# A change to a kernel

A Trainium2 kernel in raw Bass. Each change is traced through the code before it is run; then its result is given, and at the end why.

## The inputs

From the reference program:

~~~python
D_MODEL = 1024
BATCH = 1
SEQ = 512
DEPTH = 2
SSM_WIDTH = D_MODEL // 2
SSM_GROUP = 16
SSM_GROUPS = SSM_WIDTH // SSM_GROUP
SSM_STATE = 64
SSM_DT_MIN = 1e-3
SSM_DT_MAX = 1e-1
RET_HEADS = 4
RET_QK_DIM = D_MODEL // 16
RET_V_DIM = 2 * RET_QK_DIM
RET_QK_WIDTH = RET_HEADS * RET_QK_DIM
RET_V_WIDTH = RET_HEADS * RET_V_DIM
RET_CHUNK = 128
RET_THETA = 10000.0
ATT_HEADS = 8
ATT_HEAD_DIM = 64
ATT_WIDTH = ATT_HEADS * ATT_HEAD_DIM
MOBA_BLOCK = 256
MOBA_TOPK = 3
ATT_Q_CHUNK = 128
ROPE_THETA = 500000.0
ROPE_DIM = ATT_HEAD_DIM // 4
N_BRANCH = 3
FFN_HIDDEN = 2816
CONV_WIDTH = 3
NORM_EPS = 1e-6
NEG_INF = -1e30
IN_SPLITS = [SSM_WIDTH, RET_QK_WIDTH, RET_QK_WIDTH, RET_V_WIDTH, RET_V_WIDTH,
             ATT_WIDTH, ATT_WIDTH, ATT_WIDTH, N_BRANCH * D_MODEL]
N_IN = sum(IN_SPLITS)
kernel_name = "hybrid_s5_retention_moba_convffn"
~~~

The reference program's inputs, by name, type and shape:

~~~text
x: float32 [1, 512, 1024]
norm1_g: float32 [2, 1024]
w_in: float32 [2, 1024, 6656]
ssm_lambda_re: float32 [2, 32, 64]
ssm_lambda_im: float32 [2, 32, 64]
ssm_log_dt: float32 [2, 32]
ssm_b_re: float32 [2, 32, 64, 16]
ssm_b_im: float32 [2, 32, 64, 16]
ssm_c_re: float32 [2, 32, 16, 64]
ssm_c_im: float32 [2, 32, 16, 64]
ssm_d: float32 [2, 512]
ssm_w_glu: float32 [2, 512, 512]
ret_gn_g: float32 [2, 512]
attn_qn_g: float32 [2, 64]
attn_kn_g: float32 [2, 64]
w_br_ssm: float32 [2, 512, 1024]
w_br_ret: float32 [2, 512, 1024]
w_br_att: float32 [2, 512, 1024]
w_o: float32 [2, 1024, 1024]
norm2_g: float32 [2, 1024]
ffn_w_up: float32 [2, 1024, 5632]
ffn_conv_w: float32 [2, 3, 5632]
ffn_conv_b: float32 [2, 5632]
ffn_w_down: float32 [2, 2816, 1024]
~~~

## The kernel

This version passes the check below. Parts that the changes do not touch are left out, as marked.

~~~python
from contextlib import ExitStack
import numpy as np
import concourse.bass as bass
from concourse import mybir
F32 = mybir.dt.float32
F32R = mybir.dt.float32r
ALU = mybir.AluOpType
ACT = mybir.ActivationFunctionType
AX_X = mybir.AxisListType.X
P = 128
EPS = 1e-6
MASKED = -1e30
DEPTH = 2
D = 1024
L = 512
DK = D // P
SSM_W = 512
SSM_H = 16
SSM_P = 64
ST = SSM_W // SSM_H * SSM_P // P
CH = 2 * SSM_H
# ... lines 22 to 27 left out
TT = L // P
SLAB = 1024
RAW = 2
RING = 4
N_PROJ = 28
SEGS = (8, 8, FT - 16)
STREAM = []
def _stream(kind, n, kt, mt):
    first = len(STREAM)
    STREAM.extend([(kind, kt, mt)] * n)
# ... lines 38 to 44 stand in the diff
S_GR2 = _stream("gate", 4, DK, 1)
S_BR2 = _stream("branch", 2, 4, 2)
S_A = len(STREAM)
for _i in range(2):
    _stream("gate", 4, DK, 1)
    _stream("branch", 2, 4, 2)
S_O = _stream("residual", DK, DK, 1)
S_UP0 = _stream("up", 2 * SEGS[0], DK, 1)
S_UP1 = _stream("up", 2 * SEGS[1], DK, 1)
S_DN0 = _stream("residual", DK, SEGS[0], 1)
S_UP2 = _stream("up", 2 * SEGS[2], DK, 1)
# ... lines 56 to 63 stand in the diff
OWNER = ["act" if kind in ("proj", "gate", "glu") else "dve" for kind, _, mt in STREAM for _ in range(mt)]
def evacuated(t):
    return OWNER[t], OWNER[:t + 1].count(OWNER[t])
T_O = tile_of(S_O)
def tile_before(t):
    if t >= T_O + 4:
        return t - 4
    if t >= T_O + 2:
# ... lines 72 to 74 left out
    at, where = 0, {}
# ... lines 76 to 81 left out
U0, QR, KR, VR, GR, QA, KA, VA = 0, 4, 6, 8, 12, 16, 20, 24
# ... lines 83 to 87 left out
N_POINTS = 2 * (N_PROJ - 2)
# ... lines 89 to 91 left out
def point_steps(p):
# ... lines 93 to 109 left out
    a = p - N_POINTS
# ... lines 111 to 118 left out
RING_FILLS = [s for p in range(N_POINTS + 2 * len(P3)) for s in point_steps(p)]
# ... lines 120 to 123 left out
def hybrid_trunk(nc, xT, wslab, par, early, bblk, cblk, cst, outT):
    ctx = ExitStack()
    with ctx:
        def sb(name, shape, dt=F32):
            return ctx.enter_context(nc.sbuf_tensor(name, shape, dt))
        sems = []
        def sem(name):
            s = ctx.enter_context(nc.semaphore(name))
# ... lines 132 to 136 left out
        raw = sb("w_raw", [P, RAW, SLAB])
        wh = sb("w_hi", [P, RING, SLAB], F32R)
        wl = sb("w_lo", [P, RING, SLAB], F32R)
# ... lines 140 to 147 left out
        ident, r_swap, a_swap, ones, centre, blk64, mask = [const(P) for _ in range(7)]
# ... lines 149 to 153 left out
                return er[:, EARLY[name][0]:EARLY[name][1]]
            return pr[:, PAR[name][0]:PAR[name][1]]
        base = nc.sbuf_base
        KB = 1024
        arena = sb("arena", [P, int((2 * N_PROJ + 55) * KB) // 4])
        def at(name, kb, shape, dt=F32):
            return nc.alloc_sbuf_tensor_at(name, shape, dt, offset=base + int(kb * KB))
        W0 = 2 * N_PROJ
# ... lines 162 to 168 stand in the diff
        p2 = at("prod", W0 + 16, [P, 2, L])
        pq = at("prod_back", W0 + 20, [P, 2, L])
        stt = at("states", W0 + 24, [P, 2, L])
        bw = at("b_blocks", W0 + 28, [P, 2, 4, P])
        cw_ = at("c_blocks", W0 + 32, [P, 2, ST, CH])
        ph0 = at("phase_base", W0 + 36, [P, ST, 2, BASE])
        pw = at("powers", W0 + 40, [P, 2, LEVELS, ST])
        sm = at("s5_small", W0 + 41.25, [P, 20, ST])
        sd = at("ret_scores", W0 + 42.5, [P, DIAG[TT]])
        osb = at("ret_out", W0 + 47.5, [P, 2, L])
        rsq = at("ret_sq", W0 + 51.5, [P, L])
        rst = at("ret_stat", W0 + 53.5, [P, 2, 2, TT])
        cini = at("carry", W0 + 41.125, [P, 4])
# ... lines 182 to 184 left out
        gh = at("gelu_hi", W0, [P, 4, L], F32R)
        gl = at("gelu_lo", W0 + 8, [P, 4, L], F32R)
        sg = at("glu_sig", W0 + 49, [P, 2, L])
        ysh = at("ys_hi", 2 * U0, [P, 4, L], F32R)
        ysl = at("ys_lo", 2 * VR, [P, 4, L], F32R)
        merged = at("merged", W0 + 16, [P, DK, L])
        gates = at("gates", W0, [P, 4, L])
        mt = at("merge_tmp", W0 + 8, [P, 2, L])
        pp = at("probs", W0 + 32, [P, TRI[TT]])
        pt = at("probs_t", W0 + 37, [P, TT, L])
        asq = at("attn_sq", W0 + 4, [P, 2, L])
        ams = at("attn_rms", W0 + 54, [P, 2, 2 * AH // 2, TT, 2])
        kwide = at("k_rms_wide", W0 + 45, [P, 2, L])
        gswap = at("swap_gained", W0 + 34, [P, 2, P])
        atmp = at("attn_tmp", W0 + 32, [P, L])
        ast = at("attn_stat", W0 + 54.75, [P, 4, 2])
# ... lines 201 to 207 left out
        pg = ctx.enter_context(nc.psum_tensor("ps_gemm", [P, 2, L], F32))
        pb = ctx.enter_context(nc.psum_tensor("ps_pair", [P, 2, L], F32))
        py = ctx.enter_context(nc.psum_tensor("ps_out", [P, L], F32))
        pr2 = ctx.enter_context(nc.psum_tensor("ps_ring", [P, 2, L], F32))
        po = ctx.enter_context(nc.psum_tensor("ps_out2", [P, L], F32))
        s_x = [ctx.enter_context(nc.semaphore(f"x_loaded{i}")) for i in range(4)]
        s_small = ctx.enter_context(nc.semaphore("small_consts_loaded"))
        s_tables = ctx.enter_context(nc.semaphore("tables_loaded"))
# ... lines 216 to 222 stand in the diff
        s_q0, s_s0 = [ctx.enter_context(nc.semaphore(n)) for n in ("first_sq", "first_ssum")]
        s_par = sem("params_in")
        s_early, s_blk = sem("early_params_in"), sem("blocks_in")
        s_raw = [sem(f"raw_in{i}") for i in range(RAW)]
        s_hi, s_lo = sem("w_hi_done"), sem("w_lo_done")
        s_mm = sem("gemm_done")
        s_ev = {"act": sem("evacuated_by_act"), "dve": sem("evacuated_by_dve")}
        s_sq = [sem("sq_a"), sem("sq_b")]
# ... lines 231 to 243 left out
        s_yf, s_yh, s_yl = sem("ys_full"), sem("ys_hi_s"), sem("ys_lo_s")
# ... lines 245 to 261 left out
        assert nums == list(range(nums[0], nums[-1] + 1)), nums
# ... lines 263 to 268 left out
            if t < T_O:
                return pg[:, t % 2, :]
            i = (t - T_O) % 4
            return (pg[:, i, :] if i < 2 else pb[:, i - 2, :])
        def filled(eng, step, i):
            n = FILL[step, i]
            eng.wait_ge(s_fill, n + 1)
            return pr2[:, n % 2, :]
# ... lines 277 to 298 stand in the diff
                        sp.wait_ge(s_mm, tile_of(S_UP0) + 1)
# ... lines 300 to 323 stand in the diff
                src = zz[:, b, :, :].rearrange("p a t -> p (a t)").rearrange("p (a t) -> p a t", t=CHUNK)
                pool.wait_ge(s_zz, s + 1)
                if s >= 1:
                    pool.wait_ge(s_y, s)
                G.tensor_tensor(stt[:, :, :].rearrange("p a t -> p (a t)").rearrange("p (a t) -> p a t", t=CHUNK), src, C, ALU.mult)
                G.tensor_tensor(pq[:, :, :].rearrange("p a t -> p (a t)").rearrange("p (a t) -> p a t", t=CHUNK), src, S, ALU.mult)
                pool.drain().then_inc(s_bk, 1)
            def s5_back_sums(s):
                G.tensor_tensor(stt[:, 0, :], stt[:, 0, :], pq[:, 1, :], ALU.subtract)
                G.tensor_tensor(stt[:, 1, :], stt[:, 1, :], pq[:, 0, :], ALU.add)
                pool.drain().then_inc(s_st, 1)
            for k in range(DK):
                pool.wait_ge(s_q0, k + 1)
                if k == 0:
                    G.tensor_copy(ssum[:, :], sq[:, 0, :])
# ... lines 339 to 349 stand in the diff
                    if p % 2 == 0:
                        lo(4 + p // 2)
                    if p >= 3 and p % 3 == 0 and p <= 3 * ST:
# ... lines 353 to 359 stand in the diff
                pool.sem_clear(range(nums[0], nums[-1] + 1))
                pool.drain().then_inc(s_go, 1)
                pool.wait_ge(s_ack, ENGINES - 1)
                pool.drain()
                pool.sem_clear(s_go)
                pool.sem_clear(s_ack)
        @block.tensor
        def _(pe):
            T = nc.tensor
            def bank_is_free(t):
                if tile_before(t) is not None:
                    who, count = evacuated(tile_before(t))
# ... lines 372 to 378 stand in the diff
                    t = tile_of(n) + m
                    c = slice(m * P, (m + 1) * P)
                    bank_is_free(t)
                    for k in range(kt):
                        T.matmul(bank_of(t), vh[:, k, c], rh[k], start=(k == 0), stop=False)
                        T.matmul(bank_of(t), vh[:, k, c], rl[k], start=False, stop=False)
                        mm = T.matmul(bank_of(t), vl[:, k, c], rh[k], start=False, stop=(k == kt - 1))
                        if mts == 1 and k == kt // 2 - 1:
                            point(0)
                    mm.then_inc(s_mm, 1)
                    if mts == 2:
                        point(m)
# ... lines 391 to 397 stand in the diff
                    pe.wait_ge(ready, k + 1)
                    for m in range(2):
                        bank = bank_of(tile_of(n) + m)
                        c = slice(k * P, (k + 1) * P)
                        vh, vl = wh[:, (n + m) % RING, c], wl[:, (n + m) % RING, c]
                        T.matmul(bank, vh, rh[k], start=(k == 0), stop=False)
                        T.matmul(bank, vh, rl[k], start=False, stop=False)
                        mm = T.matmul(bank, vl, rh[k], start=False, stop=(k == DK - 1))
# ... lines 406 to 410 left out
            def norm_stat(i):
# ... lines 412 to 414 left out
            def spread(bank, stat):
                for q in range(TT):
                    mm = T.transpose(bank[:, P * q:P * (q + 1)], stat[:, q:q + 1].to_broadcast([P, P]), ident)
                return mm
            def norm_spread(i):
                pe.wait_ge(s_rt[i], 1)
                spread(po, nst[:, 1, :]).then_inc(s_rb[i], 1)
            def s5_in(s):
                t, j = s // 4, s % 4
                r = slice(CH * j, CH * (j + 1))
                pe.wait_ge(s_ev["act"], t + 1)
                if s >= 1:
                    pe.wait_ge(s_rot, s)
                T.matmul(pb[:, 0, :], bw[r, 0, t, :], proj[r, U0 + t, :], start=True, stop=True)
                T.matmul(pb[:, 1, :], bw[r, 1, t, :], proj[r, U0 + t, :], start=True, stop=True).then_inc(s_bu, 1)
# ... lines 430 to 446 left out
            def transposes(bank, first, x, centred=False):
                for i in range(TT):
                    out, block = bank[:, P * i:P * (i + 1)], proj[:, first + (i ^ x), P * i:P * (i + 1)]
                    if centred:
                        mm = T.matmul(out, block, centre, start=True, stop=True)
                    else:
                        mm = T.transpose(out, block, ident)
                return mm
            def ring_steps(p):
                for step, i, _ in point_steps(p):
                    if step == "swap_r":
                        if i == 0:
                            pe.wait_ge(s_ev["act"], KR + 2)
                        mm = T.matmul(claim(step, i), r_swap, proj[:, QR + i, :], start=True, stop=True)
                    if step == "turn_vr":
                        if i == 0:
                            pe.wait_ge(s_ev["act"], VR + 4)
                        mm = transposes(claim(step, i), VR, i, centred=True)
                    if step == "score_r":
# ... lines 466 to 469 left out
                        mm = T.matmul(claim(step, i)[:, P * j:L], proj[r, KR + h // 2, P * j:P * (j + 1)],
                                      proj[r, QR + h // 2, P * j:L], start=True, stop=True)
# ... lines 472 to 485 left out
                    if step == "swap_a":
# ... lines 487 to 489 left out
                        mm = T.matmul(claim(step, i), gswap[:, half, :], proj[:, tile, :], start=True, stop=True)
                    if step == "turn_va":
                        mm = transposes(claim(step, i), VA, i)
                    if step == "turn_p":
# ... lines 494 to 496 left out
                        for j in range(q + 1):
                            mm = T.transpose(bank[:, P * j:P * (j + 1)], pp[:, TRI[q] + P * j:TRI[q] + P * (j + 1)], ident)
                    mm.then_inc(s_fill, 1)
            def ret_out(p):
                g = p - RET0 - 8
                if 1 <= g <= 4 * RH:
# ... lines 503 to 508 left out
                    mm = T.matmul(po[:, P * j:L], proj[:, VR + j, P * h:P * (h + 1)], sd[:, DIAG[j]:DIAG[j + 1]],
# ... lines 510 to 519 left out
            def att_point(p):
                if p < 8 and p % 2 == 1:
# ... lines 522 to 527 left out
                    for q in range(TT):
                        mm = T.transpose(pb[:, i % 2, P * q:P * (q + 1)], kwide[:, i % 2, P * q:P * (q + 1)], ident)
                    mm.then_inc(s_kb, 1)
                v = p - HEAD0
                if 0 <= v < TT * AH:
# ... lines 533 to 540 left out
                    T.matmul(pb[:, v % 2, 0:P * (q + 1)], proj[r, QA + h // 2, P * q:P * (q + 1)],
                             proj[r, KA + h // 2, 0:P * (q + 1)], start=True, stop=True).then_inc(s_sc_, 1)
                ring_steps(N_POINTS + p)
                if v >= 7 and (v - 7) % 4 == 0 and (v - 7) // 4 < AH:
# ... lines 545 to 551 left out
                        pe.wait_ge(s_va2, 4)
                    for j in range(TT):
                        mm = T.matmul(py[b:b + AD, P * j:L], proj[:, VA + j, AD * h:AD * (h + 1)], pt[:, j, P * j:L],
                                      start=(j == 0), stop=(j == TT - 1), tile_position=(0, b))
                    mm.then_inc(s_pv, 1)
            def branch_slabs(first, n, a, point=lambda i, j: None):
                for i in range(n):
                    slab(first + i, a[0], a[1], lambda j: point(i, j))
# ... lines 560 to 565 stand in the diff
                slab_pair(0, *X, s_xl[0])
                for n in range(2, N_PROJ):
                    slab(n, *X, point=lambda i: proj_point(2 * (n - 2) + i))
                for i, n in enumerate(P3):
                    kind = STREAM[n][0]
                    if kind == "gate":
                        a = X
                    elif kind == "glu":
                        a = (tiles(gh), tiles(gl))
                    elif n < S_BR:
                        a = (tiles(ysh), tiles(ysl))
                    else:
                        a = (tiles(yrh), yrl)
                    if n == S_GLU:
                        pe.wait_ge(s_gl, 4)
                    if n == S_BS:
                        pe.wait_ge(s_yl, 4)
# ... lines 583 to 585 left out
                for n in range(S_A, S_O):
                    if n == S_A + 4:
                        pe.wait_ge(s_yal, 4)
                    slab(n, *(X if STREAM[n][0] == "gate" else (tiles(yah), tiles(yal))))
# ... lines 590 to 593 left out
                norm_stat(1)
                norm_spread(1)
                slab_pair(S_UP0, *X, s_xl[1])
                for n in range(S_UP0 + 2, N_SLABS):
                    if STREAM[n][0] == "up":
                        slab(n, *X)
                    else:
                        seg = 0 if n < S_UP2 else 1 if n < S_DN2 else 2
                        if n in (S_DN0, S_DN1, S_DN2):
                            pe.wait_ge(s_hl, sum(SEGS[:seg + 1]))
                        slab(n, [hh[:, seg % 2, k, :] for k in range(8)], [hl[:, seg % 2, k, :] for k in range(8)])
                layer_end(pe)
        @block.scalar
# ... lines 607 to 627 stand in the diff
                    act.wait_ge(s_xn[i], k + 1)
                    A.activation(xh[:, k, :], xn[:, k % 4, :], ACT.Copy).then_inc(s_xh[i], 1)
                    if i == 0 and k in (2, 5):
                        hi(2 + k // 5)
            def evac(t, dst, func=ACT.Copy, scale=1.0):
                act.wait_ge(s_mm, t + 1)
                return A.activation(dst, bank_of(t), func, scale=scale).then_inc(s_ev["act"], 1)
            def copy_transposed(bank, first, x):
                for i in range(TT):
                    A.activation(proj[:, first + i, P * (i ^ x):P * ((i ^ x) + 1)], bank[:, P * i:P * (i + 1)], ACT.Copy)
            def read_done():
                act.drain().then_inc(s_read["act"], 1)
            def proj_point(p):
# ... lines 641 to 646 left out
                for h in range(RH):
                    if g == 4 * h + 5:
                        act.wait_ge(s_o, h + 1)
                        A.activation(rsq[:, :], po[:, :], ACT.Square).then_inc(s_q2, 1)
                        if h >= 2:
                            act.wait_ge(s_yrl, h - 1)
                        A.activation(osb[:, h % 2, :], po[:, :], ACT.Copy, scale=prm("gn")[:, h:h + 1]).then_inc(s_oc, 1)
                        act.drain()
                    if g == 4 * h + 7:
                        act.wait_ge(s_r2, h + 1)
                        A.activation(rst[:, h % 2, 1, :], rst[:, h % 2, 0, :], ACT.Sqrt).then_inc(s_rr, 1)
                    if g == 4 * h + 9:
                        act.wait_ge(s_yr, h + 1)
                        A.activation(yrh[:, h, :], osb[:, h % 2, :], ACT.Copy).then_inc(s_yrh, 1)
                m = p - MSQ0
                if m >= 0 and m % 2 == 0 and m < 16:
# ... lines 663 to 665 left out
                    act.wait_ge(s_ev["act"], QA + i + 1)
                    A.activation(asq[:, i % 2, :], proj[:, QA + i, :], ACT.Square).then_inc(s_as, 1)
                if m == 18:
                    act.wait_ge(s_ar, 1)
                    A.activation(ams[:, 1, :, :, :], ams[:, 0, :, :, :], ACT.Sqrt).then_inc(s_at, 1)
            def att_point(p):
                if p < 8 and p % 2 == 0:
# ... lines 673 to 675 left out
                    A.activation(kwide[:, i % 2, :].rearrange("p (q d) -> p q d", d=AD),
                                 ams[:, 1, 4 + i, :, :].rearrange("p q h -> p (q h)").unsqueeze(2).to_broadcast([P, 2 * TT, AD]),
                                 ACT.Copy).then_inc(s_kw, 1)
# ... lines 679 to 683 left out
                if 0 <= v < TT * AH:
# ... lines 685 to 688 left out
                    A.activation(pp[:, TRI[q]:TRI[q + 1]], pb[:, v % 2, 0:P * (q + 1)], ACT.Exp, bias=ast[:, 1, v % 2:v % 2 + 1],
                                 scale=ams[:, 0, h // 2, q, h % 2:h % 2 + 1], accum_out=ast[:, 2, v % 2:v % 2 + 1]).then_inc(s_ex, 1)
                w = p - HEAD0 - 3
                if 0 <= w < TT * AH:
# ... lines 693 to 696 left out
                    A.activation(pt[:, 0:q + 1, P * q:P * (q + 1)], bank[:, 0:P * (q + 1)].rearrange("p (j c) -> p j c", c=P),
                                 ACT.Copy)
                    read_done()
                v = p - HEAD0
                if v >= 12 and (v - 12) % 8 == 0 and (v - 12) // 8 < 4:
                    t = (v - 12) // 8
                    act.wait_ge(s_pv, 2 * t + 2)
                    A.activation(yah[:, t, :], py[:, :], ACT.Copy).then_inc(s_yah, 1)
            def s5_exp(sem_dt, sem_th, sem_sc):
                A.activation(sm[:, 0, :], prm("ldt"), ACT.Exp).then_inc(sem_dt, 1)
                act.wait_ge(sem_th, 1)
                A.activation(sm[:, 2, :], sm[:, 1, :], ACT.Exp).then_inc(sem_dt, 1)
            def s5_sin(sem_th, sem_sc):
                act.wait_ge(sem_th, 2)
                A.activation(sm[:, 5, :], sm[:, 4, :], ACT.Sin)
                A.activation(sm[:, 6, :], sm[:, 4, :], ACT.Sin, scale=0.5).then_inc(sem_sc, 1)
            act.wait_ge(s_early0, 16)
            s5_exp(s_dt0, s_th0, s_sc0)
            s5_sin(s_th0, s_sc0)
            for k in range(DK):
                if k % 2 == 0:
                    act.wait_ge(s_x[k // 2], 16)
# ... lines 719 to 727 stand in the diff
                    if n >= 1:
                        hi(n + 3)
                    for i in range(2):
                        if n >= 2:
                            proj_point(2 * (n - 2) + i)
                    evac(n, proj[:, n, :], ACT.Silu if GR <= n < GR + RH else ACT.Copy)
                act.drain()
                for t in range(4):
                    act.wait_ge(s_yp, t + 1)
                    A.activation(proj[:, U0 + t, :], proj[:, U0 + t, :], ACT.Gelu_apprx_tanh)
                act.drain()
                act.wait_ge(s_y, ST)
                act.wait_ge(s_yrl, RH)
                act.wait_ge(s_fill, FILL["msq", 7] + 1)
                for t in range(4):
                    A.activation(gh[:, t, :], proj[:, U0 + t, :], ACT.Copy).then_inc(s_gh, 1)
                for i, n in enumerate(P3):
                    kind = STREAM[n][0]
# ... lines 746 to 762 stand in the diff
                        q = n - S_GR if n < S_BS else n - S_GR2
                        if n == S_GR:
                            act.wait_ge(s_mm, tile_of(S_GR))
                        if n == S_GR2:
                            act.wait_ge(s_mg, 8 + 4)
                        evac(t, gates[:, q, :], ACT.Tanh, 0.5)
                for n in range(S_A, S_O):
                    hi(n + 3)
                    if STREAM[n][0] == "gate":
# ... lines 772 to 774 left out
                        evac(tile_of(n), gates[:, q, :], ACT.Tanh, 0.5)
                act.wait_ge(s_mm, tile_of(S_O - 2))
                for k in range(DK):
                    act.wait_ge(s_mg, 16 + k + 1)
                    A.activation(xh[:, k, :], merged[:, k, :], ACT.Copy, scale=0.5).then_inc(s_mh, 1)
                dv = evacuated(tile_of(S_O))[1] - 1
                for k in range(DK):
                    hi(S_O + k + 3)
                    if k >= 1:
                        act.wait_ge(s_ev["dve"], dv + k)
                        square_step(k - 1, 1)
                act.wait_ge(s_ev["dve"], dv + DK)
                square_step(DK - 1, 1)
                norm(1)
# ... lines 789 to 795 stand in the diff
                        if g >= 2:
                            act.wait_ge(s_hd, g - 1)
                        f = m * FT + g
                        c0, w0 = PAR["cb"][0] + f, PAR["cw"][0] + 2 * 2 * FT + f
                        A.activation((cg, cu)[m][:, b, :], bank_of(t), ACT.Identity, bias=pr[:, c0:c0 + 1],
                                     scale=pr[:, w0:w0 + 1]).then_inc(s_c0, 1)
                        if m == 1:
                            act.wait_ge(s_c1, 2 * g + 1)
                            A.activation(cg[:, b, :], cg[:, b, :], ACT.Silu).then_inc(s_si, 1)
# ... lines 805 to 809 left out
                            A.activation(hh[:, seg % 2, i, :], ht[:, b, :], ACT.Copy).then_inc(s_hh, 1)
# ... lines 811 to 816 left out
                dv = evacuated(tile_of(S_DN2))[1] - 1
                for k in range(DK):
                    act.wait_ge(s_ev["dve"], dv + k + 1)
# ... lines 820 to 822 left out
        def _(dve):
            V = nc.vector
            def sum_step(k, sem_sq, sem_su):
# ... lines 826 to 828 left out
                else:
                    V.tensor_tensor(ssum[:, :], ssum[:, :], sq[:, k % 2, :], ALU.add)
                dve.drain().then_inc(sem_su, 1)
            def norm(i, g):
                dve.wait_ge(s_ss[i], 1)
                V.tensor_scalar(nst[:, 0, :], po[:, 0:TT], 1.0 / D, EPS, ALU.mult, ALU.add)
                dve.drain()
                V.reciprocal(nst[:, 0, :], nst[:, 0, :]).then_inc(s_rc[i], 1)
                dve.wait_ge(s_rb[i], 1)
                for k in range(DK + 1):
# ... lines 839 to 841 left out
                    if k >= 1:
                        dve.wait_ge(s_xh[i], k)
                        V.tensor_tensor(xl[:, k - 1, :], xn[:, (k - 1) % 4, :], xh[:, k - 1, :].bitcast(F32), ALU.subtract)\
# ... lines 845 to 850 left out
            def s5_theta(sem_early, sem_dt, sem_th):
# ... lines 852 to 857 left out
                c1 = float(np.float32(6.28125))
                c2 = float(np.float32(two_pi - c1))
                c2 = float(np.float32(np.floor(c2 * 2 ** 22) / 2 ** 22))
                c3 = float(np.float32(two_pi - c1 - c2))
                big = float(1.5 * 2 ** 23)
                V.tensor_scalar(sm[:, 7, :], sm[:, 3, :], float(np.float32(1 / two_pi)), big, ALU.mult, ALU.add)
                dve.drain()
                V.tensor_scalar(sm[:, 7, :], sm[:, 7, :], -big, None, ALU.add)
                dve.drain()
                for c in (c1, c2, c3):
                    V.scalar_tensor_tensor(sm[:, 3, :], sm[:, 7, :], -c, sm[:, 3, :], ALU.mult, ALU.add)
                    dve.drain()
                V.tensor_scalar(sm[:, 4, :], sm[:, 3, :], float(np.float32(3.1415925)), float(np.float32(-3.1415925)), ALU.min, ALU.max)
                dve.drain().then_inc(sem_th, 1)
            def s5_cos(sem_sc, sem_dt):
# ... lines 873 to 876 left out
                V.tensor_scalar(cos, cos, -2.0, 1.0, ALU.mult, ALU.add)
# ... lines 878 to 881 left out
            def s5_powers(levels):
                t1, t2 = sm[:, 14, :], sm[:, 15, :]
                for n in levels:
# ... lines 885 to 887 left out
                    tt(pw[:, 0, n, :], t1, t2, ALU.subtract)
                    V.scalar_tensor_tensor(pw[:, 1, n, :], c, 2.0, s, ALU.mult, ALU.mult)
                    dve.drain()
            def s5_first_phases(lv):
# ... lines 892 to 903 left out
                tt(ph0[:, :, 0, n:2 * n], q1, q2, ALU.subtract)
                tt(q1, C, s, ALU.mult)
                tt(q2, S, c, ALU.mult)
                tt(ph0[:, :, 1, n:2 * n], q1, q2, ALU.add)
# ... lines 908 to 916 left out
            def s5_output_blocks():
# ... lines 918 to 921 left out
                V.tensor_scalar(nre, nre, -1.0, None, ALU.add)
# ... lines 923 to 925 left out
                tt(den, t1, t2, ALU.add)
# ... lines 927 to 929 left out
                tt(fr, t1, t2, ALU.add)
# ... lines 931 to 933 left out
                tt(fi, t1, t2, ALU.subtract)
# ... lines 935 to 942 left out
                tt(cw_[:, 0, :, :], cw_[:, 0, :, :], q2, ALU.subtract)
                tt(cw_[:, 1, :, :], cw_[:, 1, :, :], q1, ALU.add)
                V.tensor_scalar(cw_[:, 1, :, :], cw_[:, 1, :, :], -1.0, None, ALU.mult)
                dve.drain().then_inc(s_cc, 1)
            def s5_phases(s):
# ... lines 948 to 953 left out
                while n < CHUNK:
# ... lines 955 to 957 left out
                    V.scalar_tensor_tensor(ph[:, b, 0, n:2 * n], ph[:, b, 0, 0:n], c, p2[:, 1, 0:n], ALU.mult, ALU.subtract)
                    V.scalar_tensor_tensor(ph[:, b, 1, n:2 * n], ph[:, b, 1, 0:n], c, p2[:, 0, 0:n], ALU.mult, ALU.add)
# ... lines 960 to 962 left out
            def s5_rotate(s):
# ... lines 964 to 974 left out
                V.tensor_tensor(zz[:, b, 0, :], zz[:, b, 0, :], p2[:, 1, :], ALU.add)
                V.tensor_tensor(zz[:, b, 1, :], zz[:, b, 1, :], p2[:, 0, :], ALU.subtract)
                dve.drain()
            def s5_scan(s):
# ... lines 979 to 981 left out
                for i in range(L // CHUNK):
                    w = slice(i * CHUNK, (i + 1) * CHUNK)
                    if i >= 1:
# ... lines 985 to 987 left out
                        V.scalar_tensor_tensor(cini[:, 2:3], last[:, 0:1], c, cini[:, 1:2], ALU.mult, ALU.subtract)
                        V.scalar_tensor_tensor(cini[:, 3:4], last[:, 1:2], c, cini[:, 0:1], ALU.mult, ALU.add)
                        dve.drain()
                    for a in range(2):
                        V.tensor_tensor_scan(zz[:, b, a, w], r, zz[:, b, a, w], cini[:, 2 + a:3 + a] if i else 0.0, ALU.mult, ALU.add)
                    dr = dve.drain()
                dr.then_inc(s_zz, 1)
            def s5_channels(t):
                dve.wait_ge(s_y, 4 * t + 4)
                V.scalar_tensor_tensor(proj[:, U0 + t, :], proj[:, U0 + t, :], prm("d")[:, t:t + 1], py[:, :], ALU.mult, ALU.add)\
# ... lines 998 to 1000 left out
            def proj_point(p):
                v = p - RET0
                if 0 <= v < 4:
                    tl, sc = QR + v, (1.0, 1.0, RQ ** -0.5, RQ ** -0.5)[v]
                    V.scalar_tensor_tensor(rsq[:, :], filled(dve, "swap_r", v), sc, r_sin, ALU.mult, ALU.mult)
                    V.scalar_tensor_tensor(proj[:, tl, :], proj[:, tl, :], sc, r_cos, ALU.mult, ALU.mult)
                    read_done()
                    V.tensor_tensor(proj[:, tl, :], proj[:, tl, :], rsq[:, :], ALU.add).then_inc(s_ro, 1)
# ... lines 1009 to 1018 left out
                for h in range(RH):
                    o, b = osb[:, h % 2, :], h % 2
                    if g == 4 * h + 6:
                        V.tensor_scalar(rst[:, b, 0, :], filled(dve, "var", h)[:, 0:TT], 1.0 / P, EPS, ALU.mult, ALU.add)
                        read_done()
                        V.reciprocal(rst[:, b, 0, :], rst[:, b, 0, :]).then_inc(s_r2, 1)
                    if g == 4 * h + 8:
                        dve.wait_ge(s_oc, h + 1)
                        dve.wait_ge(s_ev["act"], GR + h + 1)
                        V.tensor_tensor(o, o, filled(dve, "rstd_r", h), ALU.mult)
                        read_done()
                        V.tensor_tensor(o, o, proj[:, GR + h, :], ALU.mult).then_inc(s_yr, 1)
                    if g == 4 * h + 10:
                        dve.wait_ge(s_yrh, h + 1)
                        V.tensor_tensor(yrl[h], o, yrh[:, h, :].bitcast(F32), ALU.subtract).then_inc(s_yrl, 1)
                m = p - MSQ0 - 1
                if m >= 0 and m % 2 == 0 and m < 16:
                    V.tensor_scalar(ams[:, 0, m // 2, :, :].rearrange("p q h -> p (q h)"), filled(dve, "msq", m // 2)[:, 0:2 * TT],
                                    EPS, None, ALU.add)
# ... lines 1038 to 1047 left out
            def att_point(p):
                if 1 <= p < 9:
                    i, half = (p - 1) // 2, (p - 1) % 2
                    a = proj[:, QA + i + 4 * half, :]
# ... lines 1052 to 1054 left out
                    V.tensor_tensor(a, a, atmp[:, :], ALU.add)
# ... lines 1056 to 1061 left out
                if 0 <= v < TT * AH:
# ... lines 1063 to 1065 left out
                    V.tensor_tensor(diag, diag, mask, ALU.add)
# ... lines 1067 to 1082 left out
                if v >= 13 and (v - 13) % 8 == 0 and (v - 13) // 8 < 4:
                    t = (v - 13) // 8
                    dve.wait_ge(s_yah, t + 1)
                    V.tensor_tensor(yal[:, t, :], py[:, :], yah[:, t, :].bitcast(F32), ALU.subtract).then_inc(s_yal, 1)
            def merge(t, k, gate=None):
                dve.wait_ge(s_mm, t + 1)
                o = merged[:, k, :]
                if gate is None:
                    V.scalar_tensor_tensor(o, o, 1.0, bank_of(t), ALU.add, ALU.mult)
                    dve.drain().then_inc(s_ev["dve"], 1)
                else:
                    m = mt[:, k % 2, :]
                    V.scalar_tensor_tensor(m, gate, 1.0, bank_of(t), ALU.add, ALU.mult)
                    dve.drain().then_inc(s_ev["dve"], 1)
                    V.tensor_tensor(o, o, m, ALU.add)
                dve.drain().then_inc(s_mg, 1)
            def residual(t, k):
                dve.wait_ge(s_mm, t + 1)
                V.tensor_tensor(x[:, k, :], x[:, k, :], bank_of(t), ALU.add)
                dve.drain().then_inc(s_ev["dve"], 1)
# ... lines 1103 to 1107 left out
            dve.wait_ge(s_small, 16)
            dve.wait_ge(s_blk0, 32)
            with dve.Fori(0, DEPTH) as l:
# ... lines 1111 to 1115 left out
                for p in range(N_POINTS):
# ... lines 1117 to 1129 left out
                for i, n in enumerate(P3):
                    kind = STREAM[n][0]
                    t = tile_of(n)
                    if n == S_GS:
                        att_point(0)
                        for k in range(4):
                            dve.wait_ge(s_gh, k + 1)
                            V.tensor_tensor(gl[:, k, :], proj[:, U0 + k, :], gh[:, k, :].bitcast(F32), ALU.subtract).then_inc(s_gl, 1)
                    else:
                        att_point(2 * i)
                    if kind == "branch":
                        k = 2 * (n - (S_BS if n < S_BR else S_BR)) if n < S_GR2 else 4 + 2 * (n - S_BR2)
                        dve.wait_ge(s_ev["act"], OWNER[:t].count("act"))
                        merge(t, k, None if n < S_BR else gates[:, k % 4, :])
                    att_point(2 * i + 1)
# ... lines 1145 to 1160 stand in the diff
                        k = 4 * ((n - S_A) // 6) + 2 * ((n - S_A) % 6 - 4)
                        dve.wait_ge(s_ev["act"], OWNER[:t].count("act"))
                        for m in range(2):
                            merge(t + m, k + m, gates[:, k % 4 + m, :])
                for k in range(DK):
                    dve.wait_ge(s_mh, k + 1)
                    V.scalar_tensor_tensor(xl[:, k, :], merged[:, k, :], 0.5, xh[:, k, :].bitcast(F32), ALU.mult, ALU.subtract)\
                     .then_inc(s_ml, 1)
# ... lines 1169 to 1176 left out
                for n in range(S_UP0, N_SLABS):
                    t = tile_of(n)
                    if STREAM[n][0] == "up":
# ... lines 1180 to 1183 left out
                        for tap, sh in ((1, 1), (0, 2)):
                            w0 = PAR["cw"][0] + tap * 2 * FT + f
                            V.scalar_tensor_tensor(dst[:, sh:L], bank_of(t)[:, 0:L - sh], pr[:, w0:w0 + 1], dst[:, sh:L],
                                                   ALU.mult, ALU.add)
                            dr = dve.drain()
                        dr.then_inc(s_ev["dve"], 1)
                        dve.drain().then_inc(s_c1, 1)
                        if m == 1:
# ... lines 1192 to 1198 left out
                            V.tensor_tensor(hl[:, seg % 2, i, :], ht[:, b, :], hh[:, seg % 2, i, :].bitcast(F32),
                                            ALU.subtract).then_inc(s_hl, 1)
# ... lines 1201 to 1209 left out
def constants():
    f = np.float32
# ... lines 1212 to 1228 left out
    ident = np.eye(P, dtype=f)
    def swap(h, block):
        m = np.zeros((P, P), f)
# ... lines 1232 to 1240 left out
    return np.ascontiguousarray(np.concatenate(
        [ident, swap(half, RQ), swap(rh, AD), np.ones((P, P), f), (ident - f(1.0 / P)).astype(f), blk, mask,
         decay, r_cos, r_sin, a_cos, a_sin], axis=1).astype(f))
def kernel(x, norm1_g, w_in, ssm_lambda_re, ssm_lambda_im, ssm_log_dt, ssm_b_re, ssm_b_im, ssm_c_re, ssm_c_im, ssm_d,
           ssm_w_glu, ret_gn_g, attn_qn_g, attn_kn_g, w_br_ssm, w_br_ret, w_br_att, w_o, norm2_g, ffn_w_up, ffn_conv_w,
           ffn_conv_b, ffn_w_down):
    import numpy as _np
# ... lines 1248 to 1250 left out
    A = _np.asarray
    def slabs(w, cols):
        w = A(w)
        n, k, c = w.shape
        return w.reshape(n, k // P, P, c // cols, cols).transpose(0, 3, 2, 1, 4).reshape(n, c // cols, P, -1)
    w_in = A(w_in)
    g0 = P * N_PROJ
    main = slabs(w_in[:, :, :g0], P)
    gate = [slabs(w_in[:, :, g0 + D * i:g0 + D * (i + 1)], P) for i in range(3)]
    br = [slabs(w, 2 * P) for w in (w_br_ssm, w_br_ret, w_br_att)]
    up = A(ffn_w_up).reshape(DEPTH, D, 2, FT, P).transpose(0, 1, 3, 2, 4).reshape(DEPTH, D, 2 * FH)
    up = slabs(up, P)
    u1, u2 = 2 * SEGS[0], 2 * (SEGS[0] + SEGS[1])
    down, at = [], 0
    for n in SEGS:
# ... lines 1266 to 1279 stand in the diff
    cw = A(ffn_conv_w).reshape(DEPTH, 3, 2 * FT, P).transpose(0, 3, 1, 2).reshape(DEPTH, P, -1)
    par = _np.ascontiguousarray(_np.concatenate(
        [cols(norm2_g, DK), cols(ret_gn_g, RH),
         _np.concatenate([A(attn_qn_g)] * 2, axis=1)[:, :, None], _np.concatenate([A(attn_kn_g)] * 2, axis=1)[:, :, None],
         cols(ssm_d, 4), cw, cols(ffn_conv_b, 2 * FT)], axis=2))
    def wrapped(a):
        return _np.ascontiguousarray(_np.concatenate([a, a[0:1]]))
    early = wrapped(_np.concatenate([cols(norm1_g, DK), cols(ssm_lambda_re, ST), cols(ssm_lambda_im, ST), cols(ldt, ST)], axis=2))
    bblk = _np.zeros((DEPTH, P, 2, 4, P), _np.float32)
    cblk = _np.zeros((DEPTH, P, 2, ST, CH), _np.float32)
    for i, (b, c) in enumerate(((ssm_b_re, ssm_c_re), (ssm_b_im, ssm_c_im))):
        b, c = A(b), A(c)
        for s in range(ST):
            for g in range(2):
                st, ch = slice(SSM_P * g, SSM_P * (g + 1)), slice(SSM_H * g, SSM_H * (g + 1))
                row = CH * (s % 4) + SSM_H * g
                bblk[:, row:row + SSM_H, i, s // 4, st] = b[:, 2 * s + g].transpose(0, 2, 1)
                cblk[:, st, i, s, ch] = c[:, 2 * s + g].transpose(0, 2, 1)
    xT = _np.ascontiguousarray(A(x)[0].T.reshape(DK, P, L).transpose(1, 0, 2))
    arrays = {"xT": xT, "wslab": wslab, "par": par, "early": early, "bblk": wrapped(bblk), "cblk": wrapped(cblk),
              "cst": constants()}
    nc = _bacc.Bacc("TRN2", target_bir_lowering=False, num_devices=1, dynamic_dma_scratch_size=4096)
    args = [nc.dram_tensor(f"in_{n}", a.shape, _mybir.dt.from_np(a.dtype), kind="ExternalInput").ap() for n, a in arrays.items()]
    args.append(nc.dram_tensor("out_T", (P, DK, L), _mybir.dt.float32, kind="ExternalOutput").ap())
# ... lines 1304 to 1306 left out
    return _np.ascontiguousarray(o.transpose(1, 0, 2).reshape(D, L).T)[None]
~~~

## The check

Each version is built for the chip and then run in the instruction-level simulator with its race detector on. The run must end, and the outputs must be finite and agree with the reference within bounds. A version can fail by a data race, a semaphore race, a deadlock, NaN or inf, wrong values, a read of memory that it has not written, or a refusal by the build. The simulator fills memory that was never written with NaN and refuses most reads of bytes that still belong to an earlier tile.

## Change 1, to the kernel above

~~~diff
--- before.py
+++ after.py
@@ -38,7 +38,7 @@
     return first
 S_PROJ = _stream("proj", N_PROJ, DK, 1)
 S_GS = _stream("gate", DK, DK, 1)
-S_GLU = _stream("glu", 2, 4, 2)
+S_GLU = _stream("glu", 4, 4, 1)
 S_GR = _stream("gate", 4, DK, 1)
 S_BS = _stream("branch", 4, 4, 2)
 S_BR = _stream("branch", 2, 4, 2)
@@ -56,8 +56,11 @@
 S_DN1 = _stream("residual", DK, SEGS[1], 1)
 S_DN2 = _stream("residual", DK, SEGS[2], 1)
 N_SLABS = len(STREAM)
+HEAD = 2
+assert N_SLABS % RING == 0 and N_SLABS % RAW == 0
 P3 = list(range(S_GS, S_A))
 def width(n):
+    n %= N_SLABS
     return STREAM[n][1] * STREAM[n][2] * P
 def tile_of(n):
     return sum(mt for _, _, mt in STREAM[:n])
@@ -162,7 +165,7 @@
         proj = at("proj", 0, [P, N_PROJ, L])
         ssum = at("sq_sum", W0 + 53, [P, L])
         sq = at("sq", W0 + 49, [P, 2, L])
-        nst = at("norm_stat", W0 + 45, [P, 2, TT])
+        nst = at("norm_stat", W0 + 45, [P, 3, TT])
         xn = at("xn", W0, [P, 4, L])
         ph = at("phase", W0, [P, 2, 2, CHUNK])
         zz = at("scan", W0 + 8, [P, 2, 2, L])
@@ -216,7 +219,8 @@
         s_early0 = ctx.enter_context(nc.semaphore("first_early_params"))
         s_dt0, s_th0, s_sc0 = [ctx.enter_context(nc.semaphore(n)) for n in ("first_exp", "first_theta", "first_sincos")]
         s_blk0 = ctx.enter_context(nc.semaphore("first_blocks"))
-        s_head = [ctx.enter_context(nc.semaphore(f"head_slab{i}")) for i in range(2)]
+        s_raw0 = [ctx.enter_context(nc.semaphore(f"first_raw{i}")) for i in range(HEAD)]
+        s_hi0, s_lo0 = [ctx.enter_context(nc.semaphore(n)) for n in ("first_w_hi", "first_w_lo")]
         s_store = ctx.enter_context(nc.semaphore("stored"))
         s_go = ctx.enter_context(nc.semaphore("layer_go"))
         s_ack = ctx.enter_context(nc.semaphore("layer_ack"))
@@ -277,22 +281,22 @@
         block = ctx.enter_context(nc.Block())
         @block.sync
         def _(sp):
-            def fetch_head(row):
-                for n in range(2):
-                    sp.dma_start(raw[:, n, :], wslab[row + n, :, :]).then_inc(s_head[n], 16)
             sp.dma_start(er[:, :], early[0, :, :]).then_inc(s_early0, 16)
             for i in range(4):
                 k = slice(i * DK // 4, (i + 1) * DK // 4)
                 sp.dma_start(x[:, k, :], xT[:, k, :]).then_inc(s_x[i], 16)
             sp.dma_start(consts[:, 0:small], cst[:, 0:small]).then_inc(s_small, 16)
-            fetch_head(0)
+            for n in range(HEAD):
+                sp.dma_start(raw[:, n, :], wslab[n, :, :]).then_inc(s_raw0[n], 16)
             sp.dma_start(cw_[:, :, :, :], cblk[0, :, :, :, :]).then_inc(s_blk0, 16)
             sp.dma_start(bw[:, :, :, :], bblk[0, :, :, :, :]).then_inc(s_blk0, 16)
             sp.dma_start(consts[:, small:], cst[:, small:]).then_inc(s_tables, 16)
+            sp.wait_ge(s_lo0, HEAD)
             with sp.Fori(0, DEPTH) as l:
                 sp.dma_start(pr[:, :], par[l, :, :]).then_inc(s_par, 16)
-                for n in range(2, N_SLABS):
-                    sp.wait_ge(s_lo, n - RAW + 1)
+                for n in range(HEAD, N_SLABS + HEAD):
+                    if n >= HEAD + RAW:
+                        sp.wait_ge(s_lo, n - RAW + 1 - HEAD)
                     sp.dma_start(raw[:, n % RAW, 0:width(n)], wslab[l * N_SLABS + n, :, 0:width(n)])\
                       .then_inc(s_raw[n % RAW], 16)
                     if n == S_UP0 + 6:
@@ -300,24 +304,18 @@
                         sp.dma_start(er[:, :], early[l + 1, :, :]).then_inc(s_early, 16)
                         sp.dma_start(cw_[:, :, :, :], cblk[l + 1, :, :, :, :]).then_inc(s_blk, 16)
                         sp.dma_start(bw[:, :, :, :], bblk[l + 1, :, :, :, :]).then_inc(s_blk, 16)
-                sp.wait_ge(s_lo, N_SLABS)
-                fetch_head(l * N_SLABS + N_SLABS)
                 sp.wait_ge(s_blk, 32)
-                sp.wait_ge(s_head[0], 16)
-                sp.wait_ge(s_head[1], 16)
                 layer_end(sp)
             sp.dma_start(outT, x[:, :, :]).then_inc(s_store, 16)
             sp.wait_ge(s_store, 16)
         @block.gpsimd
         def _(pool):
             G = nc.gpsimd
-            def lo(n):
-                if n >= N_SLABS:
-                    return
+            def lo(n, sem_hi=s_hi, sem_lo=s_lo, before=HEAD):
                 w = width(n)
-                pool.wait_ge(s_hi, n + 1)
+                pool.wait_ge(sem_hi, n + 1 - before)
                 G.tensor_tensor(wl[:, n % RING, 0:w], raw[:, n % RAW, 0:w], wh[:, n % RING, 0:w].bitcast(F32),
-                                ALU.subtract).then_inc(s_lo, 1)
+                                ALU.subtract).then_inc(sem_lo, 1)
             def s5_back_products(s):
                 b = s % 2
                 C, S = [ph[:, b, i:i + 1, :].to_broadcast([P, 2 * L // CHUNK, CHUNK]) for i in range(2)]
@@ -339,11 +337,9 @@
                 else:
                     G.tensor_tensor(ssum[:, :], ssum[:, :], sq[:, k % 2, :], ALU.add)
                 pool.drain().then_inc(s_s0, 1)
+            for n in range(HEAD):
+                lo(n, s_hi0, s_lo0, 0)
             with pool.Fori(0, DEPTH) as l:
-                lo(0)
-                lo(1)
-                for i in range(2):
-                    pool.sem_clear(s_head[i])
                 lo(2)
                 lo(3)
                 for p in range(N_POINTS):
@@ -353,7 +349,7 @@
                         s5_back_products(p // 3 - 1)
                     if p >= 3 and p % 3 == 1 and p <= 3 * ST + 1:
                         s5_back_sums(p // 3 - 1)
-                for n in range(4 + N_POINTS // 2, N_SLABS):
+                for n in range(4 + N_POINTS // 2, N_SLABS + HEAD):
                     lo(n)
                 pool.wait_ge(s_end, ENGINES - 1)
                 pool.drain()
@@ -372,7 +368,7 @@
                     pe.wait_ge(s_ev[who], count)
             def slab(n, rh, rl, point=lambda i: None):
                 _, kt, mts = STREAM[n]
-                pe.wait_ge(s_lo, n + 1)
+                pe.wait_ge(s_lo, n + 1 - HEAD)
                 vh = wh[:, n % RING, 0:width(n)].rearrange("p (k c) -> p k c", k=kt)
                 vl = wl[:, n % RING, 0:width(n)].rearrange("p (k c) -> p k c", k=kt)
                 for m in range(mts):
@@ -391,7 +387,8 @@
                 if mts == 1:
                     point(1)
             def slab_pair(n, rh, rl, ready):
-                pe.wait_ge(s_lo, n + 2)
+                if n >= HEAD:
+                    pe.wait_ge(s_lo, n + 2 - HEAD)
                 for m in range(2):
                     bank_is_free(tile_of(n) + m)
                 for k in range(DK):
@@ -560,6 +557,7 @@
             pe.wait_ge(s_small, 16)
             pe.wait_ge(s_blk0, 32)
             pe.wait_ge(s_s0, DK)
+            pe.wait_ge(s_lo0, HEAD)
             with pe.Fori(0, DEPTH) as l:
                 norm_stat(0)
                 norm_spread(0)
@@ -607,21 +605,20 @@
         def _(act):
             A = nc.scalar
             def hi(n):
-                if n >= N_SLABS:
-                    return
                 w = width(n)
-                if n < 2:
-                    act.wait_ge(s_head[n], 16)
+                if n >= HEAD:
+                    act.wait_ge(s_raw[n % RAW], 16 * (n // RAW + 1 - HEAD // RAW))
                 else:
-                    act.wait_ge(s_raw[n % RAW], 16 * (n // RAW))
+                    act.wait_ge(s_raw0[n], 16)
                 if n >= RING:
                     act.wait_ge(s_mm, tile_of(n - RING + 1))
-                A.activation(wh[:, n % RING, 0:w], raw[:, n % RAW, 0:w], ACT.Copy).then_inc(s_hi, 1)
+                A.activation(wh[:, n % RING, 0:w], raw[:, n % RAW, 0:w], ACT.Copy).then_inc(s_hi if n >= HEAD else s_hi0, 1)
             def square_step(k, i):
                 if k >= 2:
                     act.wait_ge(s_su[i], k - 1)
                 A.activation(sq[:, k % 2, :], x[:, k, :], ACT.Square).then_inc(s_sq[i], 1)
             def norm(i):
+                A.activation(nst[:, 2, :], ident[:, 0:TT], ACT.Sqrt)
                 act.wait_ge(s_rc[i], 1)
                 A.activation(nst[:, 1, :], nst[:, 0, :], ACT.Sqrt).then_inc(s_rt[i], 1)
                 for k in range(DK):
@@ -719,9 +716,10 @@
                 if k >= 2:
                     act.wait_ge(s_s0, k - 1)
                 A.activation(sq[:, k % 2, :], x[:, k, :], ACT.Square).then_inc(s_q0, 1)
+            hi(0)
+            hi(1)
+            act.wait_ge(s_small, 16)
             with act.Fori(0, DEPTH) as l:
-                hi(0)
-                hi(1)
                 norm(0)
                 act.wait_ge(s_par, 16)
                 for n in range(N_PROJ):
@@ -746,17 +744,16 @@
                     t = tile_of(n)
                     hi(n + 3)
                     att_point(2 * i)
-                    if kind == "glu":
-                        m = 2 * (n - S_GLU)
-                        for q in range(2):
-                            if m + q >= 2:
-                                act.wait_ge(s_yl, m + q - 1)
-                            evac(t + q, sg[:, (m + q) % 2, :], ACT.Tanh, 0.5)
                     att_point(2 * i + 1)
                     if kind == "glu":
-                        for q in range(2):
-                            act.wait_ge(s_yf, m + q + 1)
-                            A.activation(ysh[:, m + q, :], sg[:, (m + q) % 2, :], ACT.Copy, scale=0.5).then_inc(s_yh, 1)
+                        m = n - S_GLU
+                        if m >= 2:
+                            act.wait_ge(s_yl, m - 1)
+                        evac(t, sg[:, m % 2, :], ACT.Tanh, 0.5)
+                    if S_GLU < n <= S_GR:
+                        m = n - S_GLU - 1
+                        act.wait_ge(s_yf, m + 1)
+                        A.activation(ysh[:, m, :], sg[:, m % 2, :], ACT.Copy, scale=0.5).then_inc(s_yh, 1)
                     if kind == "gate" and n < S_GLU:
                         evac(t, merged[:, n - S_GS, :], ACT.Tanh, 0.5)
                     elif kind == "gate":
@@ -789,7 +786,8 @@
                 g = 0
                 for n in range(S_UP0, N_SLABS):
                     t = tile_of(n)
-                    hi(n + 3)
+                    if n + 3 < N_SLABS + HEAD:
+                        hi(n + 3)
                     if STREAM[n][0] == "up":
                         m, b = (t - tile_of(S_UP0)) % 2, g % 2
                         act.wait_ge(s_mm, t + 1)
@@ -1145,16 +1143,15 @@
                     if kind == "branch":
                         merge(t + 1, k + 1, None if n < S_BR else gates[:, k % 4 + 1, :])
                     if kind == "glu":
-                        for q in range(2):
-                            m = 2 * (n - S_GLU) + q
-                            dve.wait_ge(s_ev["act"], evacuated(t + q)[1])
-                            V.scalar_tensor_tensor(sg[:, m % 2, :], sg[:, m % 2, :], 1.0, proj[:, U0 + m, :], ALU.add, ALU.mult)\
-                             .then_inc(s_yf, 1)
-                        for q in range(2):
-                            m = 2 * (n - S_GLU) + q
-                            dve.wait_ge(s_yh, m + 1)
-                            V.scalar_tensor_tensor(ysl[:, m, :], sg[:, m % 2, :], 0.5, ysh[:, m, :].bitcast(F32), ALU.mult, ALU.subtract)\
-                             .then_inc(s_yl, 1)
+                        m = n - S_GLU
+                        dve.wait_ge(s_ev["act"], evacuated(t)[1])
+                        V.scalar_tensor_tensor(sg[:, m % 2, :], sg[:, m % 2, :], 1.0, proj[:, U0 + m, :], ALU.add, ALU.mult)\
+                         .then_inc(s_yf, 1)
+                    if S_GLU < n <= S_GR:
+                        m = n - S_GLU - 1
+                        dve.wait_ge(s_yh, m + 1)
+                        V.scalar_tensor_tensor(ysl[:, m, :], sg[:, m % 2, :], 0.5, ysh[:, m, :].bitcast(F32), ALU.mult, ALU.subtract)\
+                         .then_inc(s_yl, 1)
                 for n in range(S_A, S_O):
                     if STREAM[n][0] == "branch":
                         t = tile_of(n)
@@ -1266,14 +1263,14 @@
         w = slabs(A(ffn_w_down)[:, at * P:(at + n) * P], P)
         down.append(_np.concatenate([w, _np.zeros(w.shape[:3] + (SLAB - w.shape[3],), w.dtype)], axis=3))
         at += n
-    parts = [main, gate[0], slabs(ssm_w_glu, 2 * P), gate[1][:, 0:4], br[0]]
+    parts = [main, gate[0], _np.concatenate([slabs(ssm_w_glu, P), _np.zeros((DEPTH, 4, P, SLAB // 2), _np.float32)], axis=3), gate[1][:, 0:4], br[0]]
     parts += [br[1][:, 0:2], gate[1][:, 4:8], br[1][:, 2:4]]
     parts += [gate[2][:, 0:4], br[2][:, 0:2], gate[2][:, 4:8], br[2][:, 2:4]]
     parts += [slabs(w_o, P), up[:, :u2], down[0], up[:, u2:], down[1], down[2]]
     wslab = _np.concatenate(parts, axis=1)
     assert wslab.shape[1] == N_SLABS
     wslab = wslab.reshape(DEPTH * N_SLABS, P, SLAB)
-    wslab = _np.concatenate([wslab, wslab[0:2]])
+    wslab = _np.concatenate([wslab, wslab[0:HEAD]])
     def cols(a, n):
         return A(a).reshape(DEPTH, n, P).transpose(0, 2, 1)
     ldt = _np.repeat(A(ssm_log_dt)[:, :, None], SSM_P, axis=2)
~~~

### Trace

1. The hunks in order.
 - `S_GLU`: 2 slabs of 2 tiles become 4 slabs of 1 tile.
 - `HEAD = 2`, an assert, and `width` modulo `N_SLABS`.
 - `nst` grows from `[P, 2, TT]` to `[P, 3, TT]`.
 - `s_head` gives way to `s_raw0`, `s_hi0` and `s_lo0`.
 - SP: head fetch before the loop; in the loop slabs 2 to `N_SLABS + 1`.
 - Pool: `lo(0)`, `lo(1)` before the loop; `s_lo` offset by HEAD.
 - PE: `slab` and `slab_pair` waits shifted; a wait on `s_lo0`.
 - ACT: `hi` waits, a dummy Sqrt in `norm`, head conversion before the loop, GLU software-pipelined, a guard on the last `hi`.
 - DVE: GLU pipelined to match.
 - Host: GLU slabs of 512 columns, zero padded.

2. Stream count. Starts: proj 0, GS 28, GLU 36, GR 40, BS 44, BR 48, GR2 50, BR2 54, A 56, O 68, UP0 76, UP1 92, DN0 108, UP2 116, DN1 128, DN2 136, and N_SLABS = 144 (FT = 22). 144 divides by 4 and by 2, so the assert holds. The host list adds to 28+8+4+4+4+2+4+2+4+2+4+2+8+32+8+12+8+8 = 144. Each GLU slab is 4·128 = 512 columns plus 512 zeros, and `width(36)` = 512. Tile numbers are unchanged: GLU keeps 4 tiles, 36 to 39, all owned by ACT.

3. Can the raw ring be overwritten early? Slab n waits `s_lo >= n - 3`. `lo(2)` is count 1, so `lo(n-2)` is count n−3, which is exact. n = 2 and 3 have no wait inside the loop. In layer 0 SP has passed `sp.wait_ge(s_lo0, HEAD)`. In layer 1 `lo(144)` and `lo(145)` precede `pool.drain().then_inc(s_go, 1)`, and the layer handshake holds SP for that. The last row read is 144+145 = 289, of 290 rows in `wslab`.

4. DMA counts. `s_raw[0]` serves n = 2, 4, …, 144, which is 72 DMAs; `hi(144)` waits 16·(72+1−1) = 1152, exact. `s_raw[1]` serves 3 to 145, also 72. n = 2 waits for 16. Two DMAs on one semaphore are never both in flight, since the later waits for `lo` of the earlier. The Trainium skill's DMA page says only the full increment means landed, and these waits ask for full multiples.

5. Do the clears race? SP no longer waits on head DMAs, but `hi(144)` and `hi(145)` wait for both of them, and `lo` then waits for `hi`. ACT reaches the end handshake only afterwards, and Pool clears after `pool.wait_ge(s_end, ENGINES - 1)`. The three new head names come straight from `ctx`, not `sem()`, so they lie outside the cleared list and are consumed once, before the loops.

6. Weight ring on ACT, Pool and PE. `hi(144)` runs at n = 141 and waits `s_mm >= tile_of(141)`, so slab 140 of slot 0 is finished. `hi(145)` waits `tile_of(142)`, so slab 141 of slot 1 is finished. At n = 143 the guard tests 146 < 146 and skips. Pool issues `lo(2)`, `lo(3)`, then 4 to 29 in the points, then 30 to 145: 144 in all, matching `hi` (`hi(2)` and `hi(3)` in `norm`, then n+3). PE's `slab` waits n−1, which is `lo(n)`. `slab_pair(76)` waits 76, which is `lo(77)`. For `slab_pair(0)` PE has waited `s_lo0 >= 2` in layer 0, and the handshake after Pool's drain orders layer 1. `hi(2)` and `hi(3)` in layer 1 rewrite slots of slabs 142 and 143, closed by the same handshake.

7. Start-up cycle? SP issues early parameters, x, small constants, the two heads, blocks and tables before it waits `s_lo0`. ACT's `hi(0)` needs only `s_raw0[0]`; Pool finishes its sums and waits `s_hi0`. Pool's sums need ACT's squares, which come first on ACT. No engine waits on something SP issues later.

8. Dummy Sqrt. It reads `ident[:, 0:TT]`; `act.wait_ge(s_small, 16)` stands before the loop, and PE uses the same wait for its constants. It writes 16 bytes at W0+45 KiB+32. Printed overlaps are `sd` (42.5 to 47.5) and `kwide` (45 to 49). In `norm(0)` nothing has touched them this layer, and the handshake orders the last layer. In `norm(1)` ACT has waited for all eight S_O residuals, long after PE's last read. Is the write ordered before later `sd` writes? It precedes the real Sqrt carrying `s_rt`, and the skill's PSUM page calls ScalarE's queue strict FIFO; later drains on ACT precede those uses too. `s5_sin` relies on an increment on the second of two ACT operations likewise. Sqrt of 0 and 1 is finite, and nothing reads the result.

9. GLU by hand.
 - n = 36: ACT evacuates tile 36 to `sg[0]`; DVE makes yf = 1.
 - n = 37: ACT evacuates to `sg[1]`, waits yf ≥ 1, writes `ysh[0]` (yh = 1); DVE makes yf = 2, then `ysl[0]`, yl = 1.
 - n = 38: ACT waits yl ≥ 1, refills `sg[0]`, waits yf ≥ 2, writes `ysh[1]`; DVE makes yf = 3 and yl = 2.
 - n = 39: yl ≥ 2, `sg[1]` refilled, `ysh[2]`; DVE makes yf = 4, yl = 3.
 - n = 40: ACT waits yf ≥ 4, `ysh[3]`; DVE makes yl = 4.
 
 `ysh[m]` lies on `proj[U0 + m]`; DVE's read of that tile is the one that raises yf to m+1, so the overwrite follows it. PE at S_BS waits `s_yl >= 4`.

10. Does the pipelining lock? PE's slab n needs bank t−2 evacuated, done at the end of ACT's iteration n−2. A GLU slab now has its first point mid-slab and its second after the `s_mm` increment, which is the gate shape; ACT and DVE run both points before the GLU work. ACT's wait at n = 38 needs DVE's end of n = 37, which needs only ACT's end of n = 37. No cycle appears. At n = 40 `gates[0]` over `gh` still waits `s_mm >= tile_of(40)`, so all four GLU tiles are finished.

11. Two more P3 slabs give 56 attention points instead of 52. All use `2*len(P3)` or loop over `P3`, so sequences stay equal across engines. The last printed step is v = 37 and fitted in 52 points. The placement of `yah`, `yal` and `yrh` is left out; the writing of `yah` and `yal` by attention progress rather than slab number keeps the printed waits (`s_yal >= 4` at S_A+4) valid.

12. Forecast: no count is off by one, and each removed wait has a replacement. The riskiest new access is the next layer's slabs 144 and 145 written into slots 0 and 1 ahead of the layer boundary; `act.wait_ge(s_mm, tile_of(n - RING + 1))` and the drained `s_go` handshake close it. The left-out buffer addresses are the residual doubt. A pass is expected.

Verdict before the run: it passes the check (chance of passing: 86 in 100).

### Result

The version passed the check.

## Why change 1 passed

A near version failed with a data race:

~~~text
RaceCondition: Single-core race (core 0)
WRITE(w_raw) without proper synchronization with prior op WRITE(w_raw) that updates first_raw0 to 16, but this WRITE only waited on first_raw0 >= 0. Both are SDMA packets (numbered per (queue, engine) ring, over the whole run, in the order their producers registered them): prior is packets on HWDGE queue of SP (qSPDynamicHW) engines 0,1,2,3,4,5,6,7,8,9,10,11,12,13,14,15 (#6 on engine 0); current is packets on HWDGE queue of SP (qSPDynamicHW) engines 0,1,2,3,4,5,6,7,8,9,10,11,12,13,14,15 (#12 on engine 0): same ring (engine 0), but no packet from #6 up to (not including) #12 carries DMB or WB,  [cut]
[cut]
~~~

From that version to this one:

~~~diff
--- before.py
+++ after.py
@@ -292,4 +292,5 @@
             sp.dma_start(bw[:, :, :, :], bblk[0, :, :, :, :]).then_inc(s_blk0, 16)
             sp.dma_start(consts[:, small:], cst[:, small:]).then_inc(s_tables, 16)
+            sp.wait_ge(s_lo0, HEAD)
             with sp.Fori(0, DEPTH) as l:
                 sp.dma_start(pr[:, :], par[l, :, :]).then_inc(s_par, 16)
~~~

The easiest place to break is the first refill of `raw` inside the SP loop. With `HEAD = 2` and `RAW = 2`, `if n >= HEAD + RAW` skips the wait for n = 2 and 3, so those DMAs write `raw` slots 0 and 1, which hold the head slabs, with no wait of their own.

In layer 0 the line that protects them is `sp.wait_ge(s_lo0, HEAD)` before the loop. `s_lo0` reaches 2 only after `lo(1)`. Each `lo` follows its `hi`, which waited 16 on `s_raw0[n]`. So both head DMAs have landed and both slots have been read by ACT and Pool.

The near version differs by that one line. Its message names two `w_raw` writes on SP's queue, the prior one raising `first_raw0` to 16 and the current one having waited only for 0. If each DMA counts as one packet on engine 0, #6 is head slab 0 and #12 is the loop's n = 2, so that is the likely pair.

The rule comes from the message and agrees with the Trainium skill's DMA page: sharing a ring does not order two DMAs' writes, and a wait on the completion semaphore does. In layer 1 the reuse is ordered by Pool's `lo(144)`, `lo(145)` and the drained `s_go` handshake. The near version on a chip: not run.

The trace in hindsight. The forecast was right. Step 3 decided it: it saw that n = 2 and 3 carry no wait in the loop and closed this with `sp.wait_ge(s_lo0, HEAD)`, the exact line that the near version lacks. Step 12 named another access as the riskiest, the early slabs 144 and 145.



The counts recheck: 144 slabs, 72 DMAs per `s_raw`, 1152 for `hi(144)`, 56 attention points. Steps 3, 5 and 6 rested partly on the left-out `layer_end` body, step 8 on buffer addresses and step 11 on left-out placements such as `HEAD0`. The pass settles these for the simulator only.

To carry over. When a prefetch is hoisted out of a loop and the loop's first refills skip their wait, find the wait before the loop that covers both the earlier DMA's completion and its readers, because a shared DMA ring does not order the writes.
